# A change to a kernel

A Trainium2 kernel in raw Bass. Each change is traced through the code before it is run; then its result is given, and at the end why.

## The inputs

From the reference program:

~~~python
D_MODEL = 1024
BATCH = 1
SEQ = 256
DEPTH = 2
N_MEM = 256
MIX_HALF = D_MODEL // 2
A_HEADS = 4
A_HEAD_DIM = MIX_HALF // A_HEADS
DILATED_GROUPS = ((128, 1), (512, 4), (2048, 16))
PAD_MULTIPLE = 2048
RG_WIDTH = MIX_HALF
RG_BLOCKS = 4
RG_BLOCK_DIM = RG_WIDTH // RG_BLOCKS
RG_C = 8.0
CONV_WIDTH = 4
POOL_WINDOWS = (2, 4, 8, 16)
POOL_GROUP_DIM = D_MODEL // len(POOL_WINDOWS)
XA_HEADS = 4
XA_HEAD_DIM = D_MODEL // XA_HEADS
D_FF = 4 * D_MODEL
IN_COLS = 3 * MIX_HALF + 2 * RG_WIDTH
N_EVEN = (DEPTH + 1) // 2
N_ODD = DEPTH // 2
EPS = 1e-6
MEM_LEN = 256
HEAD_DIM = 64
N_CONV_GROUPS = 6
CONV_CH = N_CONV_GROUPS * HEAD_DIM
CONV_WIDTH_2 = 31
N_Q_HEADS = 6
N_KV_HEADS = 2
SWA_Q = N_Q_HEADS * HEAD_DIM
SWA_KV = N_KV_HEADS * HEAD_DIM
WINDOW = 128
BLOCK = 128
N_MEM_HEADS = 4
MEM_W = N_MEM_HEADS * HEAD_DIM
D_MIX = CONV_CH + SWA_Q + MEM_W
D_IN = 2 * CONV_CH + SWA_Q + 2 * SWA_KV + MEM_W
D_FF_2 = 2816
ROPE_THETA = 10000.0
_drawn_inputs = setup_inputs
def setup_inputs(seed=0):
    out = dict(first_inputs(seed))
    for name, value in second_inputs(seed + 1).items():
        if name != "x":
            out[name + "_2"] = value
    return out
def setup_inputs(seed=0):
    import zlib
    import numpy as np
    out = dict(_drawn_inputs(seed))
    spreads = {}
    factors = {'mem_norm_g': 8.0,
     'mix_norm_g': 4.711,
     'xattn_norm_g': 8.0,
     'ev_q_norm_g': 8.0,
     'ev_k_norm_g': 8.0,
     'ev_gate_a_b': 8.0,
     'ev_gate_x_b': 8.0,
     'xa_q_norm_g': 8.0,
     'xa_k_norm_g': 8.0,
     'ffn1_norm_2': 5.941,
     'mix_norm_2': 5.474,
     'conv_b_2': 3.491,
     'conv_ln_g_2': 18.051,
     'conv_ln_b_2': 21.975,
     'swa_q_norm_2': 8.0,
     'swa_k_norm_2': 8.0,
     'swa_sinks_2': 32.4,
     'mem_norm_2': 8.0,
     'mem_q_norm_2': 8.0,
     'mem_k_norm_2': 8.0,
     'ffn2_norm_2': 6.538}
    for name, (base, spread) in spreads.items():
        noise = np.random.default_rng([zlib.crc32(name.encode()), seed]).standard_normal(out[name].shape)
        drawn = base * np.exp(spread * noise) if base else spread * noise
        out[name] = __import__('jax').numpy.asarray(drawn.astype(out[name].dtype))
    for name, factor in factors.items():
        out[name] = (out[name] * factor).astype(out[name].dtype)
    return out
~~~

## The kernel

This version passes the check below. Parts that the changes do not touch are left out, as marked.

~~~python
from contextlib import ExitStack
import itertools
import concourse.bass as bass
from concourse import mybir
import numpy as np
F32, F32R, BF16, I32 = mybir.dt.float32, mybir.dt.float32r, mybir.dt.bfloat16, mybir.dt.int32
ACT, ALU, AX = mybir.ActivationFunctionType, mybir.AluOpType, mybir.AxisListType
P = 128
S, D = 256, 1024
NT, KC = S // P, D // P
EPS = 1e-6
UNIT = 2048
SLOTS, LOW_SLOTS = 4, 6
# ... lines 14 to 19 left out
    at, out = 0, {}
# ... lines 21 to 32 left out
CONST, N_CONST = _columns([("ident", P), ("ones", P), ("freq", 32)])
MS, RX, MM, RM, EM, EMM = (slice(a, a + 2) for a in (0, 2, 4, 6, 8, 10))
MSJ, RJ = slice(12, 14), slice(14, 16)
HEADS = 16
SOFT = 48
POSF = slice(80, 82)
WH = 10
W_NM, W_DEN, W_SINK, W_NSINK, W_VAR = 96, 116, 136, 148, slice(154, 156)
VECTOR_STEPS = frozenset(("conv_tap", "decay", "lam_step", "trig_step", "den", "rden", "rowmax", "hsum", "hgain", "rot_sin",
                          "rot_cos", "tap", "oscaled", "inverse", "em", "qgain", "pad", "ypad",
                          "scan_in", "scan", "fold", "joined_gain", "gelu", "qk_gain", "mq_gain", "xnew", "caffine"))
class Marks:
    def __init__(self, nc, ctx, known):
        self.nc, self.ctx, self.known = nc, ctx, known
        self.sems, self.counts, self.values = {}, {}, {}
    def sem(self, name):
        if name not in self.sems:
            self.sems[name] = self.ctx.enter_context(self.nc.semaphore(name))
            self.counts[name] = 0
        return self.sems[name]
    def mark(self, name, *key, n=1):
        signal = "vector_step" if name in VECTOR_STEPS else name
        sem = self.sem(signal)
        self.counts[signal] += n
        assert (name, key) not in self.values, (name, key)
        self.values[name, key] = self.counts[signal]
        return sem, n
    def landed(self, name, *key):
        return self.mark(name, *key, n=16)
    def at(self, name, *key):
        signal = "vector_step" if name in VECTOR_STEPS else name
        return self.sem(signal), self.known[name, key] if self.known else 1
class Buffers:
    def __init__(self, nc, ctx):
        def sb(name, shape, dt=F32):
            return ctx.enter_context(nc.sbuf_tensor(name, shape, dt))
        self.w_hi = sb("w_hi", [P, SLOTS, UNIT], F32R)
        with nc.sbuf_tensor("raw", [P, LOW_SLOTS, UNIT], F32) as came:
            self.came = came
        self.w_lo = sb("w_lo", [P, LOW_SLOTS, UNIT], F32R)
        self.x = sb("x", [P, KC, S])
        self.xT = sb("xT", [P, KC, 2, S], F32R)
        self.memT = sb("memT", [P, KC, 2, S], F32R)
        with nc.sbuf_tensor("arena", [P, 16, 1024], F32) as arena:
# ... lines 77 to 86 stand in the diff
        self.trig = sb("trig", [P, 2, NT, 32])
        self.ident_b = sb("ident_b", [P, P], BF16)
        self.neg_b = sb("neg_b", [P, 2, 512], BF16)
        self.pos_i = sb("pos_i", [P, NT], I32)
        self.pairs = sb("pairs", [P, 3 * 286])
        self.ps = ctx.enter_context(nc.psum_tensor("ps", [P, 8, 512], F32))
    def raw(self, u, cs):
        return self.came[:, u % LOW_SLOTS, cs]
    def lo(self, u, cs):
        return self.w_lo[:, u % LOW_SLOTS, cs]
    def hi(self, u, cs):
        return self.w_hi[:, u % SLOTS, cs]
    def c(self, name):
        return self.cst[:, CONST[name]]
    def g1(self, name):
        return self.sm[:, SMALL[name]]
    def gain(self, name):
        return self.sm[:, SMALL["g_" + name]]
    def lp(self, name):
        return self.par[:, LAYER[name]]
    def slot2(self, a):
        return self.arena[:, a:a + 2, :]
    def flat2(self, a):
        return self.arena[:, a:a + 2, :].rearrange("p a n -> p (a n)")
    def quad(self, a):
        return self.arena[:, a, :].rearrange("p (c n) -> p c n", c=4)
    def half(self, a, j):
        return self.arena[:, a, 512 * j:512 * j + 512]
    def pair(self, bank):
        return self.ps[:, bank, :].rearrange("p (k n) -> p k n", k=2)
    def hid(self, j):
        return self.tmp[:, j, :].rearrange("p (k n) -> p k n", k=2)
    def pb(self, tag):
        return self.arena[:, {"at": 0, "xa": 12, "sw": 7}[tag[:2]], :]
    def ptb(self, tag):
        return self.arena[:, {"at": 1, "xa": 13, "sw": 8}[tag[:2]], :]
    def taps_of(self, block, s, g):
        if block == 2:
            at = P * (2 * s + g)
            return self.tmp.rearrange("p a n -> p (a n)")[:, at:at + P]
        j = 2 * SHARED * block + 2 * (s - SHIFTS + SHARED) + g
        place, at = ((5, P * j) if j < 8 else (15, 512 + P * (j - 8)) if j < 12 else ((j - 12) // 2, 768 + P * (j % 2)))
        return self.arena[:, place, at:at + P]
    def by_head(self, col, heads):
        n = len(heads) if col == W_SINK else WH
        return self.stat[:, col:col + NT * n].rearrange("p (t h) -> p t h", t=NT)[:, :, heads.start:heads.stop]
    def xr(self):
        return self.flat2(0)[:, 0:4 * 259].rearrange("p (c n) -> p c n", c=4)
    def sq(self, c):
        return self.ff[:, 2 + c % 4, :]
    def sq_pair(self, b):
        return self.ff[:, 2 + 2 * (b % 2):4 + 2 * (b % 2), :]
    def acc(self):
        return self.ff[:, 6, :]
    def acc_m(self):
        return self.ff[:, 7, :]
    def factor(self):
        return self.ff[:, 8, :]
    def acc_j(self):
        return self.ff[:, 9, :]
# ... lines 147 to 202 left out
        at, n = t * P * self.tiles(pair, 0), P * self.tiles(pair, t)
# ... lines 204 to 212 left out
        at, dst = b.ps[:, 6:8, 0:390], b.arena[:, 9, 0:768]
    else:
        at, dst = b.ps[:, 2:4, 0:260], b.arena[:, 10, 512:1024]
# ... lines 216 to 226 left out
def shared_sums(b):
    return b.ff[:, 0:2, :]
def by_parity(ap):
    return ap.rearrange("p (n q) -> p q n", q=2)
def tensor_program(nc, b, M):
    pe, ps, at, mark = nc.tensor, b.ps, M.at, M.mark
    ident = b.c("ident")
    def tile(out, u, j, src, k, first, last):
        cs = slice(j * P, j * P + P)
        pe.matmul(out, b.hi(u, cs), src[:, k, 0, :], start=first, stop=False)
        pe.matmul(out, b.lo(u, cs), src[:, k, 0, :], start=False, stop=False)
        return pe.matmul(out, b.hi(u, cs), src[:, k, 1, :], start=False, stop=last)
    def high_part(bank, u, j, src, k, first):
        pe.matmul(ps[:, bank, :].rearrange("p (a n) -> p a n", a=2), b.hi(u, slice(j * P, j * P + P)), src[:, k, :, :],
                  start=first, stop=False)
    def low_part(bank, u, j, src, k, last):
        return pe.matmul(ps[:, bank, 0:S], b.lo(u, slice(j * P, j * P + P)), src[:, k, 0, :], start=False, stop=last)
    def up_unit(u, bank, of=None):
        pe.wait_ge(*at("hi", u))
        if of is None:
# ... lines 247 to 249 left out
            pe.wait_ge(*at("lo", u))
# ... lines 251 to 253 left out
        else:
            for k in range(KC):
# ... lines 256 to 258 left out
                if k == 0:
                    pe.wait_ge(*at("lo", u))
# ... lines 261 to 263 left out
    def head_unit(u, bank, of=None):
        pe.wait_ge(*at("lo", u))
# ... lines 266 to 272 left out
    def rows_part(u, out, t, src, ks, pitch, off, first, last_k):
        ts, n = slice(t * P, t * P + P), out.shape[-1]
        for j, k in enumerate(ks):
            cs = slice(off + j * pitch, off + j * pitch + n)
            h, l = src[:, k, 0, ts], src[:, k, 1, ts]
            pe.matmul(out, h, b.hi(u, cs), start=(first and j == 0), stop=False)
            pe.matmul(out, h, b.lo(u, cs), start=False, stop=False)
            last = pe.matmul(out, l, b.hi(u, cs), start=False, stop=(last_k and j == len(ks) - 1))
        return last
    def rows_units(u0, banks, src, halves, n, per_unit, between=None):
        for i, k in enumerate(range(0, KC, per_unit)):
# ... lines 284 to 286 left out
            pe.wait_ge(*at("lo", u))
# ... lines 288 to 293 left out
    def value_unit(u, bank):
        pe.wait_ge(*at("lo", u))
# ... lines 296 to 298 left out
    def out_projection(u0, f, order, wait_chunk, before=None, first_banks=range(4)):
        for i, ks in enumerate(order):
            u = u0 + i
            pe.wait_ge(*at("lo", u))
            if i < 3:
                for j, k in enumerate(ks):
                    wait_chunk(k)
                    for bk in first_banks if i + j == 0 else range(4):
                        out = b.pair(4 + bk)
                        if before:
                            before(k, bk)
                        for h in range(2):
                            last = tile(out[:, h, :], u, 8 * j + 2 * bk + h, b.xT, k, i + j + h == 0, False)
            else:
                for k in ks:
                    wait_chunk(k)
                for bk in range(4):
                    out = b.pair(4 + bk)
                    for h in range(2):
                        for j, k in enumerate(ks):
                            last = tile(out[:, h, :], u, 8 * j + 2 * bk + h, b.xT, k, False, j == 1 and h == 1)
                    if bk < 3:
                        last.then_inc(*mark("xo", f, bk))
            last.then_inc(*mark("unit", u))
    def column_sums(name, src, bank, at_col=0):
        for t in range(NT):
            last = pe.matmul(ps[:, bank, at_col + t:at_col + t + 1], src[:, t * P:t * P + P], b.c("ones")[:, 0:1],
                             start=True, stop=True)
        last.then_inc(*mark("csum", name))
    def stream_sums(f, bank):
        rest = chunks_left(f)
        pe.wait_ge(*(at("sqsum_x0") if f == "x0" else at("sqsum", f, KC - 1 - len(rest))))
        if rest:
            pe.wait_ge(*at("sq", f, KC - 1))
        srcs = [b.acc()] + [b.sq(c) for c in rest]
        for t in range(NT):
            for n, src in enumerate(srcs):
                last = pe.matmul(ps[:, bank, t:t + 1], src[:, t * P:t * P + P], b.c("ones")[:, 0:1], start=(n == 0),
                                 stop=(n == len(srcs) - 1))
        last.then_inc(*mark("csum", f))
    def memory_sums(tag, bank):
        pe.wait_ge(*at("sqsum_m", tag))
        column_sums(tag, b.acc_m(), bank)
# ... lines 342 to 349 stand in the diff
        return last
    def key_columns(l, pair, banks, order=(0, 1), between=None):
        tag = f"xk{l}{pair}"
        for t in order:
            pe.wait_ge(*at("hrow", tag, t))
            if between and t == order[1]:
                between()
            chunk_transposes(banks[t], b.k_rows(pair)[:, t, :], 4).then_inc(*mark("ctr", tag, t))
    def scores(tag, i, hd, bank):
        masked = hd.get("neg") is not None
        for t in range(NT):
            n = P * seen(tag, t)
            out = ps[:, bank, t * S:t * S + n]
            if masked:
                pe.matmul(out, b.ident_b[:, :], hd["neg"][:, t * S:t * S + n], start=True, stop=False)
            for j, (q, k) in enumerate(zip(hd["q"], hd["k"])):
                last = pe.matmul(out, q[:, t * P:t * P + P], k[:, 0:n], start=(j == 0 and not masked),
                                 stop=(j == len(hd["q"]) - 1))
        last.then_inc(*mark("sc", tag, i))
    def turned(tag, i, bank):
        pb = b.pb(tag)[:, (i % 2) * 512:(i % 2) * 512 + 512].rearrange("p (t n) -> p t n", t=NT)
        pe.wait_ge(*at("pn", tag, i))
        for t in range(NT):
            for mm in range(seen(tag, t)):
                c = turned_column(tag, mm, t)
                last = pe.transpose(ps[:, bank, c:c + P], pb[:, t, mm * P:mm * P + P], ident)
        last.then_inc(*mark("pt", tag, i))
    def product(tag, i, hd, bank):
        ptb = b.ptb(tag)[:, (i % 2) * 512:(i % 2) * 512 + 512]
        pe.wait_ge(*at("ptc", tag, i))
        for cc, (p0, p1, off) in enumerate(hd["place"]):
            for mm in range(NT):
                t0 = mm if tag == "at0" else 0
                c, n = turned_column(tag, mm, t0), S - t0 * P
                last = pe.matmul(ps[p0:p1, bank, off + t0 * P:off + S], hd["v"](mm, cc), ptb[:, c:c + n],
                                 start=(mm == 0), stop=(mm == NT - 1))
        last.then_inc(*mark("pv", tag, i))
    def feed_forward(f, u, gated, after_first, after_second, in_down=None):
# ... lines 388 to 410 left out
        for oc in range(KC):
# ... lines 412 to 417 left out
            while done < per_out:
                run = range(done, min(per_out, done + 16 - at_tile % 16))
                j0 = at_tile % 16 - done
                pe.wait_ge(*at("hi", v))
                if in_one(f, oc):
                    pe.wait_ge(*at("lo", v))
                    for kc in run:
                        last = tile(ps[:, bank, 0:S], v, j0 + kc, b.hT, kc, kc == 0, kc == per_out - 1)
                else:
                    for kc in run:
                        if oc == 0 and kc % 2 == 0:
                            pe.wait_ge(*at("hlo", f, kc // 2))
                        high_part(bank, v, j0 + kc, b.hT, kc, kc == 0)
                    pe.wait_ge(*at("lo", v))
                    for kc in run:
                        last = low_part(bank, v, j0 + kc, b.hT, kc, kc == per_out - 1)
                at_tile += len(run)
                done += len(run)
                if at_tile % 16 == 0:
                    last.then_inc(*mark("unit", v))
                    v += 1
                elif done == per_out:
                    last.then_inc(*mark("oc", f, oc))
            if in_down and oc == 5:
                in_down()
    def nothing():
        pass
    def start_unit(u, bank):
        out = b.pair(bank)
        for half in range(2):
            pe.wait_ge(*at("hi_half", u, half))
            for k in range(4 * half, 4 * half + 4):
                if u == U_XR:
                    pe.wait_ge(*at("xlo", "x0", k))
                for h in range(2):
                    hi = b.hi(u, slice((2 * k + h) * P, (2 * k + h) * P + P))
                    for part in range(2):
                        pe.matmul(out[:, h, :], hi, b.xT[:, k, part, :], start=(k + h + part == 0), stop=False)
            pe.wait_ge(*at("lo_half", u, half))
            for k in range(4 * half, 4 * half + 4):
                for h in range(2):
                    lo = b.lo(u, slice((2 * k + h) * P, (2 * k + h) * P + P))
                    last = pe.matmul(out[:, h, :], lo, b.xT[:, k, 0, :], start=False, stop=(k == KC - 1 and h == 1))
        last.then_inc(*mark("unit", u))
    def idle_zeros(n):
        zeros = b.arena[:, 15, 0:512].bitcast(BF16)
        pe.wait_ge(*at("idle_zeros"))
        for i in range(n):
            pe.matmul(ps[:, 7, :], zeros[:, 0:P], zeros[:, 0:512], start=True, stop=True)
# ... lines 467 to 473 stand in the diff
    head_unit(U_G + 1, 3)
    pe.wait_ge(*at("factor", "x0"))
    def memory_sums_in_0(k):
        if k == 4:
            pe.wait_ge(*at("scaled", "xr", 0))
            memory_sums("mem1", 0)
    rows_units(U_QK, ((4, 5), (6, 7)), b.xT, 2, 512, 2, memory_sums_in_0)
    pe.wait_ge(*at("ms_m", "mem1"))
    pe.wait_ge(*at("conv", 3))
    pe.wait_ge(*at("d_gates"))
    gw = b.par[:, 0:1024].rearrange("p (g n) -> p g n", g=8)
    def gates(g):
        for ch in range(4):
            last = pe.matmul(ps[:, 2 + ch // 2, HALVES[ch % 2]], gw[:, 4 * g + ch, :], b.quad(2)[:, ch, :], start=True,
                             stop=True)
        last.then_inc(*mark("gmm", g))
    pe.wait_ge(*at("scaled", "gate", 1))
    gates(0)
    rows_units(U_V, ((0,), (1,)), b.xT, 1, 512, 4)
    pe.wait_ge(*at("sig", 0))
    gates(1)
    for name, off, bank in (("k", 512, 6), ("q", 0, 4)):
        for t in range(NT):
            pe.wait_ge(*at("hrow", "qk", t))
            if name == "k" and t == 0:
                pe.wait_ge(*at("hrow", "qk", 1))
            chunk_transposes(bank + t, b.slot2(10)[:, t, off:off + 512], 4).then_inc(*mark("ctr", name, t))
    def keys_pair(l, pair, banks):
        rows_units(U_KEYS[l][pair], ((banks[0],), (banks[1],)), b.memT, 1, 512, 4)
    pe.wait_ge(*at("vcopy", "at0", 1))
    keys_pair(0, 0, (0, 1))
    at0 = even_heads(b)
    pe.wait_ge(*at("mask"))
    pe.wait_ge(*at("col", "q", 1))
    pe.wait_ge(*at("kcol", "k", 1))
    scores("at0", 0, at0[0], 4)
    scores("at0", 1, at0[1], 5)
    value_unit(U_VALUES[0][0], 6)
# ... lines 512 to 522 left out
    pe.wait_ge(*at("lo", u))
    for t in range(NT):
        last = rows_part(u, ps[:, 6 + t, :], t, b.memT, [0, 1, 2, 3], 512, 0, True, False)
# ... lines 526 to 528 left out
    pe.wait_ge(*at("lo", u + 1))
    for t in range(NT):
        last = rows_part(u + 1, ps[:, 6 + t, :], t, b.memT, [4, 5, 6, 7], 512, 0, False, True)
# ... lines 532 to 552 left out
        tag, heads, bank, uq = f"xa{l}", cross_heads(l), (2, 3, 0, 1), U_Q[l]
# ... lines 554 to 601 left out
    def spread_in_6(f):
        return lambda: spread(f, 6)
    feed_forward("mlp0", U_FF[0], False, sums_in_6("mlp0"), spread_in_6("mlp0"))
    pe.wait_ge(*at("lo", U_POOL))
    for g in range(4):
        for j in range(2):
            pe.wait_ge(*at("xlo", "mix1", 2 * g + j))
        for t in range(NT):
            ts, out = slice(t * P, t * P + P), ps[:, 2 * t + g // 2, HALVES[g % 2]]
            for j in range(2):
                h, l = b.xT[:, 2 * g + j, 0, ts], b.xT[:, 2 * g + j, 1, ts]
                cs = slice((2 * g + j) * S, (2 * g + j) * S + S)
                pe.matmul(out, h, b.hi(U_POOL, cs), start=(j == 0), stop=False)
                pe.matmul(out, h, b.lo(U_POOL, cs), start=False, stop=False)
                last = pe.matmul(out, l, b.hi(U_POOL, cs), start=False, stop=(j == 1))
# ... lines 617 to 623 left out
        bank, off, g = kc // 2, (kc % 2) * S, kc // 2
        pe.matmul(ps[:, bank, off:off + S], b.slot2(6)[:, 0, kc * P:kc * P + P], am[:, 0, g, :], start=True, stop=False)
        last = pe.matmul(ps[:, bank, off + P:off + S], b.slot2(6)[:, 1, kc * P:kc * P + P], am[:, 1, g, P:S],
                         start=False, stop=True)
# ... lines 628 to 644 left out
    for l in range(2):
# ... lines 646 to 662 left out
        spread(mx, 4)
# ... lines 664 to 671 left out
        pe.wait_ge(*at("lo", u0 + L_MK))
# ... lines 673 to 675 left out
        pe.wait_ge(*at("scaled", f"conv{l}", 2))
# ... lines 677 to 679 left out
        pe.wait_ge(*at("lo", u0 + L_MV))
# ... lines 681 to 694 left out
        def window_turned(i):
            pe.wait_ge(*at("ex", tag, i))
            for side in range(2):
                for t in range(NT):
                    for mm in range(W.tiles(i, t)):
                        c = W.column(i, mm, t)
                        last = pe.transpose(ps[:, 2 * (i % 2) + side, c:c + P], W.p[i % 2][:, t, side, mm * P:mm * P + P], ident)
# ... lines 702 to 741 left out
        def memory_columns(name, rows):
            pe.wait_ge(*at("hrow", f"{name}{l}", 1))
            for t in range(NT):
                for j in range(2):
                    last = pe.transpose(ps[:, 5, (2 * t + j) * P:(2 * t + j + 1) * P], rows[:, t, j * P:(j + 1) * P], ident)
            last.then_inc(*mark("ctr", f"{name}{l}"))
        memory_columns("mk", W.mk_rows)
        def rows_turned(group):
            rows = window_rows(b, group)[1]
            pe.wait_ge(*at("orow", l, group.start))
            for k in range(len(group) // 2):
                bank = 0 if group == MEM else (6, 6, 7)[k]
                for t in range(NT):
                    last = pe.transpose(ps[:, bank, (k % 2) * S + t * P:(k % 2) * S + t * P + P], rows[:, t, k * P:k * P + P],
                                        ident)
# ... lines 757 to 785 left out
        def conv_sums():
            pe.wait_ge(*at("third", l))
            pe.wait_ge(*at("taps", l))
            for k in range(3):
                last = pe.matmul(ps[:, 3, 0:S], b.c("ones"), yc[:, k, :], start=(k == 0), stop=(k == 2))
            last.then_inc(*mark("chsum", l))
        def conv_variance():
            pe.wait_ge(*at("csq", l))
            for t in range(NT):
                for k in range(3):
                    last = pe.matmul(ps[:, 1, t:t + 1], lt[:, k, t * P:t * P + P], b.c("ones")[:, 0:1], start=(k == 0),
                                     stop=(k == 2))
            last.then_inc(*mark("csum", f"conv{l}"))
# ... lines 799 to 803 left out
        def before(k, bk):
# ... lines 805 to 811 left out
            if (k, bk) == (3, 3):
                spread(f"conv{l}", 1)
        out_projection(u0 + L_WO, fb, ((0, 1), (2, 3), (4, 5), (6, 7)), chunk, before, (2, 3, 0, 1))
        feed_forward(fb, u0 + L_FFB, True, sums_in_6(fb), spread_in_6(fb), memory_2(1) if l == 0 else None)
    def output_rows(c):
        pe.wait_ge(*at("xg", c))
        for t in range(NT):
            last = pe.transpose(ps[:, 2 * t + c // 4, (c % 4) * P:(c % 4) * P + P],
                                b.tmp[:, c // 2, (c % 2) * S + t * P:(c % 2) * S + t * P + P], ident)
# ... lines 821 to 824 left out
    for t in range(NT):
        pe.matmul(ps[:, 4, t:t + 1], b.acc()[:, t * P:t * P + P], b.c("ones")[:, 0:1], start=(t == 0), stop=False)
    pe.wait_ge(*at("sq", "out", KC - 1))
    for t in range(NT):
        last = pe.matmul(ps[:, 4, t:t + 1], b.sq(KC - 1)[:, t * P:t * P + P], b.c("ones")[:, 0:1], start=False, stop=(t == 1))
# ... lines 830 to 840 left out
def scalar_program(nc, b, M, d):
    act, ps, at, mark, landed = nc.scalar, b.ps, M.at, M.mark, M.landed
    done_units = [0]
    def highs(upto):
        while done_units[0] <= prepared(upto):
# ... lines 846 to 849 left out
            act.activation(b.hi(u, slice(0, width(u))), b.raw(u, slice(0, width(u))), ACT.Copy).then_inc(*mark("hi", u))
# ... lines 851 to 855 left out
    def x_chunk(f, c):
# ... lines 857 to 865 left out
        if f == "ffn1_1":
# ... lines 867 to 869 left out
            act.activation(b.ff[:, 2 + c % 2, :], b.x[:, c, :], ACT.Square).then_inc(*mark("sq", f, c))
            act.activation(b.ff[:, 4 + c % 2, :], b.x[:, c, :], ACT.Square,
# ... lines 872 to 883 left out
    def factor(f, bank):
        act.wait_ge(*at("spread", f))
        if f == "ffn1_1":
            act.activation(b.ff[:, 1, :], ps[:, bank, S:2 * S], ACT.Copy).then_inc(*mark("factor_j"))
        act.activation(b.factor(), ps[:, bank, 0:S], ACT.Copy).then_inc(*mark("factor", f))
    def second_half(u, tmp, bank, name, j, free=None):
# ... lines 890 to 897 left out
    def summed_squares(tag, srcs, junks, ready, col, heads):
        n = 512 // heads
        for t in range(NT):
            act.wait_ge(*at(*ready[t]))
            for h in range(heads):
                c = col + t * heads + h
# ... lines 904 to 906 left out
    def exponentials(tag, i, bank, factors=None, sink=None):
# ... lines 908 to 950 left out
    def feed_forward(f, u, gated, nxt, spare=None):
# ... lines 952 to 976 left out
        for dn, oc in enumerate(down_ends(gated)):
            v = u + (2 * n if gated else n) + dn
            if oc is not None:
                if not in_one(f, oc):
# ... lines 981 to 983 left out
                    act.activation(b.ff[:, 0, :], ps[:, 4 + oc % 4, S:2 * S], ACT.Copy).then_inc(*mark("ohalf", f, oc))
# ... lines 985 to 996 left out
    for half in range(2):
# ... lines 998 to 1002 left out
        act.activation(b.hi(0, cs), b.raw(0, cs), ACT.Copy).then_inc(*mark("hi_half", U_XR, half))
        if half == 0:
            act.dma_start(b.cst[:, :], d["const"]).then_inc(*landed("d_ident"))
    for half in range(2):
        cs = slice(1024 * half, 1024 * half + 1024)
        act.wait_ge(*at(f"d_second{half}"))
        act.activation(b.hi(1, cs), b.raw(1, cs), ACT.Copy).then_inc(*mark("hi_half", U_XR + 1, half))
# ... lines 1010 to 1028 left out
    act.wait_ge(*at("d_ident"))
    act.activation(b.ident_b[:, :], b.c("ident"), ACT.Copy)
# ... lines 1031 to 1061 left out
    for t in range(NT):
        act.activation(b.arena[:, 7, t * 512:t * 512 + 512], ps[:, t, :], ACT.Copy,
                       scale=b.stat[:, RX][:, t:t + 1]).then_inc(*mark("vcopy", "at0", t))
# ... lines 1065 to 1114 left out
        tag, uq, uo, bank = f"xa{l}", U_Q[l], U_O[l], (2, 3, 0, 1)
# ... lines 1116 to 1154 left out
    def rotary(i):
        act.wait_ge(*at("trig_arg", i))
        act.activation(b.trig[:, i, :, :].rearrange("p a n -> p (a n)"), b.ff[:, 7, 128:192],
# ... lines 1158 to 1165 left out
    for t in range(NT):
        act.activation(b.slot2(6)[:, t, :].rearrange("p (a n) -> p a n", a=2), ps[:, 2 * t:2 * t + 2, :], ACT.Copy,
                       scale=b.stat[:, RX][:, t:t + 1]).then_inc(*mark("zrow", t))
# ... lines 1169 to 1204 left out
    for l in range(2):
# ... lines 1206 to 1224 left out
        act.wait_ge(*at("scaled", f"conv{l}", 2))
# ... lines 1226 to 1240 left out
        for t, bank in enumerate((7, 4)):
            act.wait_ge(*at("tile0", u0 + L_MQ + 1) if t == 0 else at("unit", u0 + L_MQ + 1))
            act.activation(W.v[:, t, :, 0:64], ps[:, bank, 256:384].rearrange("p (h c) -> p h c", h=2), ACT.Copy,
                           scale=b.stat[:, RX][:, t:t + 1]).then_inc(*mark("vcopy", f"sw{l}", t))
# ... lines 1245 to 1351 left out
    for t in range(NT):
        act.activation(b.tmp[:, 4 + 2 * t, :], ps[:, 2 * t, :], ACT.Copy,
                       scale=b.stat[:, RX][:, t:t + 1]).then_inc(*mark("done_left", t))
    act.wait_ge(*at("done_left", 1))
    act.dma_start(d["out"][P:2 * P, 0:512], b.tmp[:, 6, :]).then_inc(*landed("d_out_b"))
def vector_program(nc, b, M, d):
    dve, ps, at, mark = nc.vector, b.ps, M.at, M.mark
    done_units = [1]
    def lows(upto):
        while done_units[0] <= prepared(upto):
            u = done_units[0]
            done_units[0] += 1
            cs = slice(0, width(u))
            dve.wait_ge(*at("hi", u))
            dve.tensor_tensor(b.lo(u, cs), b.raw(u, cs), b.hi(u, cs).bitcast(F32), ALU.subtract).then_inc(*mark("lo", u))
    def gain_of(f):
        return b.g1("g_joined") if f == "ffn1_1" else b.gain(f)
    def x_low(f, c):
        dve.wait_ge(*at("xhi", f, c))
        dve.scalar_tensor_tensor(b.xT[:, c, 1, :], b.x[:, c, :], gain_of(f)[:, c:c + 1], b.xT[:, c, 0, :].bitcast(F32),
                                 ALU.mult, ALU.subtract).then_inc(*mark("xlo", f, c))
    def x_pairs(f, u0):
        def add(bk):
            dve.wait_ge(*(at("xo", f, bk) if bk < 3 else at("unit", u0 + 3)))
            xs = b.x[:, 2 * bk:2 * bk + 2, :]
            dve.tensor_tensor(xs, b.pair(4 + bk), xs, ALU.add).then_inc(*mark("xadd", f, 2 * bk + 1))
        def low(bk):
            x_low(f, 2 * bk)
            x_low(f, 2 * bk + 1)
        add(0)
        add(1)
        low(0)
        add(2)
        low(1)
        add(3)
        low(2)
        low(3)
    def mean(f, bank):
        dve.wait_ge(*at("csum", f))
        dve.tensor_scalar(b.stat[:, EM], ps[:, bank, 0:2], EPS / D, EPS * EPS, ALU.mult, ALU.add).then_inc(*mark("em", f))
        dve.tensor_scalar(b.stat[:, MS], ps[:, bank, 0:2], 1.0 / D, EPS, ALU.mult, ALU.add).then_inc(*mark("ms", f))
    def memory_mean(tag, bank):
# ... lines 1394 to 1399 stand in the diff
            dve.reciprocal(b.stat[:, RX], b.stat[:, MS]).then_inc(*mark("inverse", f))
# ... lines 1401 to 1412 stand in the diff
        dve.tensor_tensor(dst, ps[:, bank:bank + 2, 0:S], tmp, ALU.add).then_inc(*mark(label, *(
            (name, j) if label != "u32" else (name[:-1], j))))
    def wide_factor(n):
        return b.factor().unsqueeze(1).broadcast_to([P, n, S])
    def scaled(dst, name, j, u, bank, of):
        dve.wait_ge(*at("factor", of))
        dve.wait_ge(*at("unit", u))
        dve.tensor_tensor(dst, b.pair(bank), wide_factor(2), ALU.mult).then_inc(*mark("scaled", name, j))
    def memory_low(tag, src, c):
        dve.wait_ge(*at("mhi", tag, c))
        dve.scalar_tensor_tensor(b.memT[:, c, 1, :], src[:, c, :], b.gain(tag)[:, c:c + 1], b.memT[:, c, 0, :].bitcast(F32),
                                 ALU.mult, ALU.subtract).then_inc(*mark("mlo", tag, c))
    def chunk_sum(tag, sq, dst, done):
        dve.tensor_tensor(sq[:, 0:4, :], sq[:, 0:4, :], sq[:, 4:8, :], ALU.add).then_inc(*mark("fold", tag, 0))
        dve.wait_ge(*at("fold", tag, 0))
        dve.tensor_tensor(sq[:, 0:2, :], sq[:, 0:2, :], sq[:, 2:4, :], ALU.add).then_inc(*mark("fold", tag, 1))
        dve.wait_ge(*at("fold", tag, 1))
        dve.tensor_tensor(dst, sq[:, 0, :], sq[:, 1, :], ALU.add).then_inc(*done)
    def memory_squares(tag, sq):
        dve.wait_ge(*at("msq", tag))
        chunk_sum(tag, sq, b.acc_m(), mark("sqsum_m", tag))
    def head_norms(tag, dsts, srcs, junks, heads, width, col, em, em_ready, gain_row=None, between=None, summed=False):
        def hv(ap):
            return ap.rearrange("p (h c) -> p h c", h=heads)
        dve.wait_ge(*at(*em_ready))
        for t in range(NT):
            ss = b.stat[:, col + t * heads:col + (t + 1) * heads]
            dve.wait_ge(*at("hsq", tag, t))
            if not summed:
                dve.tensor_reduce(ss, hv(junks[t]), AX.X, ALU.add).then_inc(*mark("hsum", tag, t))
                dve.wait_ge(*at("hsum", tag, t))
            dve.tensor_scalar(ss, ss, 1.0 / width, b.stat[:, em][:, t:t + 1], ALU.mult, ALU.add).then_inc(*mark("hms", tag, t))
        if between:
            between()
        for t in range(NT):
            dve.wait_ge(*at("hroot", tag, t))
            ss = b.stat[:, col + t * heads:col + (t + 1) * heads]
            dve.tensor_tensor(hv(dsts[t]), hv(srcs[t]), ss.unsqueeze(2).broadcast_to([P, heads, width]),
                              ALU.mult).then_inc(*mark("hrow", tag, t))
# ... lines 1452 to 1458 left out
    def largest(tag, i, bank, sink=None):
# ... lines 1460 to 1495 left out
    def head_low(tag, i, ks, bank):
        n = ks.stop - ks.start
        dve.wait_ge(*at("ohi", tag, i))
        dve.tensor_tensor(b.xT[:, ks, 1, :], ps[:, bank, 0:n * S].rearrange("p (k n) -> p k n", k=n),
                          b.xT[:, ks, 0, :].bitcast(F32), ALU.subtract).then_inc(*mark("olo", tag, i))
    def feed_forward(f, u, gated, nxt, spare=None, in_up=None):
        n = FF2_UPS if gated else FF1_UPS
        for j in range(n):
# ... lines 1504 to 1542 left out
            dve.tensor_tensor(b.hT[:, 2 * j:2 * j + 2, 1, :], h32, b.hT[:, 2 * j:2 * j + 2, 0, :].bitcast(F32),
                              ALU.subtract).then_inc(*mark("hlo", f, j))
            if gated:
                lows(v + 4)
            if in_up:
                in_up(j)
        s = b.ff[:, 1, :]
        for dn, oc in enumerate(down_ends(gated)):
            v = u + (2 * n if gated else n) + dn
            if oc is not None:
                if in_one(f, oc):
                    dve.wait_ge(*out_ready(M, f, u, gated, oc))
                    dve.wait_ge(*at("xadd", nxt, oc - 1))
                    dve.tensor_tensor(s, ps[:, 4 + oc % 4, 0:S], b.factor(), ALU.mult).then_inc(*mark("oscaled", f, oc))
                else:
                    dve.wait_ge(*at("ohalf", f, oc))
                    dve.tensor_tensor(s, ps[:, 4 + oc % 4, 0:S], b.ff[:, 0, :], ALU.add).then_inc(*mark("osum", f, oc))
                    dve.wait_ge(*at("osum", f, oc))
                    dve.tensor_tensor(s, s, b.factor(), ALU.mult).then_inc(*mark("oscaled", f, oc))
                dve.wait_ge(*at("oscaled", f, oc))
                xs = b.x[:, oc, :]
                dve.scalar_tensor_tensor(xs, s, 0.5 if gated else 1.0, xs, ALU.mult, ALU.add).then_inc(*mark("xadd", nxt, oc))
                if oc == KC - 1 and nxt != "out":
                    x_low(nxt, oc)
            lows(v + 3)
            if oc is not None and oc < KC - 1 and nxt != "out":
                x_low(nxt, oc)
            if spare:
                spare(dn)
    dve.wait_ge(*at("d_small"))
    for half in range(2):
        for c in range(4 * half, 4 * half + 4):
            x_low("x0", c)
        cs = slice(1024 * half, 1024 * half + 1024)
        dve.wait_ge(*at("hi_half", U_XR, half))
        dve.tensor_tensor(b.lo(0, cs), b.raw(0, cs), b.hi(0, cs).bitcast(F32),
                          ALU.subtract).then_inc(*mark("lo_half", U_XR, half))
    for half in range(2):
        cs = slice(1024 * half, 1024 * half + 1024)
        dve.wait_ge(*at("hi_half", U_XR + 1, half))
# ... lines 1583 to 1588 stand in the diff
    lows(2)
    dve.memset(b.xr()[:, :, 0:3], 0.0).then_inc(*mark("pad"))
    raw1, sq1 = b.raw_mem(None)
    xr_in, gate4 = b.xr()[:, :, 3:259], b.quad(8)
    lows(3)
    mean("x0", 4)
    diagonal("x0")
    for c in range(4):
        memory_low("mem1", raw1, c)
    lows(4)
    for c in range(4, KC):
        memory_low("mem1", raw1, c)
    for j in range(2):
        scaled(xr_in[:, 2 * j:2 * j + 2, :], "xr", j, U_XR + j, j, "x0")
    lows(5)
    memory_squares("mem1", sq1)
    dve.wait_ge(*at("scaled", "xr", 1))
    dve.wait_ge(*at("pad"))
    cw = b.g1("conv_w")
    def even_conv(ch):
        xc = b.quad(2)[:, ch, :]
        dve.tensor_scalar(xc, b.xr()[:, ch, 0:S], cw[:, ch:ch + 1], b.g1("conv_b")[:, ch:ch + 1], ALU.mult,
                          ALU.add).then_inc(*mark("conv_tap", ch, 0))
        for j in range(1, 4):
            dve.wait_ge(*at("conv_tap", ch, j - 1))
            i = dve.scalar_tensor_tensor(xc, b.xr()[:, ch, j:j + S], cw[:, 4 * j + ch:4 * j + ch + 1], xc, ALU.mult,
                                         ALU.add)
            i.then_inc(*(mark("conv", ch) if j == 3 else mark("conv_tap", ch, j)))
    even_conv(0)
    lows(6)
    lam, ab, ee, zz, neg = b.g1("lam"), b.rg[:, 1, :], b.rg[:, 2, :], b.rg[:, 3, :], b.rg[:, 0, :]
    dve.tensor_scalar(neg, lam, -1.0, None, ALU.mult).then_inc(*mark("lam_step", "neg"))
    dve.wait_ge(*at("lam_step", "neg"))
    dve.tensor_tensor(ab, lam, neg, ALU.max).then_inc(*mark("lam", "abs"))
    for j in range(2):
        scaled(gate4[:, 2 * j:2 * j + 2, :], "gate", j, U_G + j, 2 + j, "x0")
    lows(7)
    memory_mean("mem1", 0)
    gate, gtmp = b.arena[:, 8, :], b.arena[:, 9, :]
# ... lines 1628 to 1650 left out
    for t in range(NT):
        dve.wait_ge(*at("ctr", "q", t))
        dve.tensor_scalar(b.quad(6)[:, :, t * P:t * P + P], ps[:, 4 + t, :].rearrange("p (k n) -> p k n", k=4),
                          b.g1("ev_q")[:, 0:1], None, ALU.mult).then_inc(*mark("col", "q", t))
# ... lines 1655 to 1685 left out
    dve.tensor_tensor(b.xT[:, 0:4, 1, :], b.quad(8), b.xT[:, 0:4, 0, :].bitcast(F32), ALU.subtract).then_inc(*mark("ylo"))
# ... lines 1687 to 1692 left out
        tag, uq, uo, bank = f"xa{l}", U_Q[l], U_O[l], (2, 3, 0, 1)
# ... lines 1694 to 1742 left out
    ang, kk, red, posf = b.ff[:, 7, 0:64], b.ff[:, 7, 64:128], b.ff[:, 7, 128:192], b.stat[:, POSF]
# ... lines 1744 to 1804 left out
    for l in range(2):
# ... lines 1806 to 1810 left out
        def stream_normed(j):
# ... lines 1812 to 1814 left out
            for c in range(4 * j - 4, 4 * j):
                dve.scalar_tensor_tensor(b.x[:, c, :], b.x[:, c, :], b.gain("final_0")[:, c:c + 1], b.ff[:, 1, :], ALU.mult,
# ... lines 1817 to 1824 left out
        def conv_scaled(j):
            dve.wait_ge(*at("factor", mx))
            dve.wait_ge(*at("unit", u0 + L_CONV + j))
            dve.tensor_tensor(z6[:, 2 * j:2 * j + 2, :], b.pair(j), wide_factor(2),
                              ALU.mult).then_inc(*mark("scaled", f"conv{l}", j))
# ... lines 1830 to 1875 left out
        dve.tensor_tensor(x1, r3, r2, ALU.subtract)
# ... lines 1877 to 1908 left out
                dve.tensor_tensor(den, sums, b.by_head(W_SINK, SWA), ALU.add).then_inc(*mark("den", tag, 0))
                dve.wait_ge(*at("den", tag, 0))
            dve.reciprocal(den, den if group == SWA else sums).then_inc(*mark("rden", tag, group.start))
            dve.wait_ge(*at("rden", tag, group.start))
            for t in range(NT):
                o = dve.tensor_tensor(dst[:, t, :].rearrange("p (h c) -> p h c", h=n), src[:, t, :, 0:64],
                                      den[:, t, :].unsqueeze(2).broadcast_to([P, n, 64]), ALU.mult)
            o.then_inc(*mark("orow", l, group.start))
        def row_lows(group):
            dve.wait_ge(*at("ohi", tag, group.start))
            parts = ((slice(3, 5), b.pair(0)),) if group == MEM else ((slice(0, 2), b.pair(6)), (slice(2, 3), ps[:, 7:8, 0:S]))
            for ks, src in parts:
                o = dve.tensor_tensor(b.xT[:, ks, 1, :], src, b.xT[:, ks, 0, :].bitcast(F32), ALU.subtract)
            o.then_inc(*mark("olo", tag, group.start))
        lows(u0 + L_MQ + 4)
        run_taps(12)
        soft(2)
        run_taps(9)
        soft(3)
        sink_arguments()
        lows(u0 + L_MK + 3)
        run_taps(5)
        soft(4)
        normalized_rows(SWA)
        run_taps(4)
        lows(u0 + L_MV + 3)
        run_taps(3)
        row_lows(SWA)
        run_taps(2)
        normalized_rows(MEM)
        run_taps(2 * VECTOR_TAPS)
        dve.wait_ge(*at("second", l))
        for ch in range(2):
            dve.wait_ge(*at("tap", l, VECTOR_TAPS - 1, ch))
        dve.tensor_tensor(yc[:, 0:2, :], yc[:, 0:2, :], shared_sums(b), ALU.add).then_inc(*mark("taps", l))
        row_lows(MEM)
        dve.wait_ge(*at("chsum", l))
        dve.scalar_tensor_tensor(yc, ps[:, 3, 0:S].unsqueeze(1).broadcast_to([P, 3, S]), -1.0 / 384, yc, ALU.mult,
                                 ALU.add).then_inc(*mark("centred", l))
# ... lines 1948 to 1956 stand in the diff
            dve.tensor_tensor(yc[:, k, :], yc[:, k, :], ps[:, 1, 0:S], ALU.mult).then_inc(*mark("cnormed", l, k))
        for k in range(3):
            dve.wait_ge(*at("cnormed", l, k))
            dve.tensor_scalar(ya[:, k, :], yc[:, k, :], b.lp("ln_g")[:, k:k + 1], b.lp("ln_b")[:, k:k + 1],
                              ALU.mult, ALU.add).then_inc(*mark("caffine", l, k))
        def conv_gate(k):
            dve.wait_ge(*at("caffine", l, k))
            dve.wait_ge(*at("csg", l, k))
            dve.tensor_tensor(ya[:, k, :], ya[:, k, :], lt[:, k, :], ALU.mult).then_inc(*mark("conv_gate", l, k))
        def conv_low(k):
            dve.wait_ge(*at("ychi", l, k))
            dve.tensor_tensor(b.xT[:, 5 + k, 1, :], ya[:, k, :], b.xT[:, 5 + k, 0, :].bitcast(F32),
                              ALU.subtract).then_inc(*mark("yclo", l, k))
        conv_gate(0)
        conv_gate(1)
        conv_low(0)
        conv_gate(2)
        conv_low(1)
        conv_low(2)
        lows(u0 + L_WO + 4)
        x_pairs(fb, u0 + L_WO)
        lows(u0 + L_WO + 6)
        feed_forward(fb, u0 + L_FFB, True, "ffn1_1" if l == 0 else "out", memory_in_down(1) if l == 0 else None)
    dve.wait_ge(*at("csum", "out"))
    dve.tensor_scalar(b.stat[:, MS], ps[:, 4, 0:2], 1.0 / D, EPS, ALU.mult, ALU.add).then_inc(*mark("ms", "out"))
    dve.wait_ge(*at("root", "out"))
    dve.wait_ge(*at("yrows", KC - 1))
    for t in range(NT):
        dve.tensor_scalar(b.tmp[:, 5 + 2 * t, :], ps[:, 2 * t + 1, :], b.stat[:, RX][:, t:t + 1], None,
                          ALU.mult).then_inc(*mark("done_right", t))
def gpsimd_program(nc, b, M):
    pool, at, mark = nc.gpsimd, M.at, M.mark
    def power(dst, src, n, done):
        pool.tensor_tensor(dst, src, b.mhalf[:, 0:n], ALU.pow).then_inc(*done)
    def root(f):
        pool.wait_ge(*at("ms", f))
        power(b.stat[:, RX], b.stat[:, MS], 2, mark("root", f))
    def memory_root(tag):
        pool.wait_ge(*at("ms_m", tag))
        power(b.stat[:, RM], b.stat[:, MM], 2, mark("root", tag))
    def head_roots(tag, col, heads):
        for t in range(NT):
            pool.wait_ge(*at("hms", tag, t))
            ss = b.stat[:, col + t * heads:col + (t + 1) * heads]
# ... lines 2001 to 2018 left out
    def joined_sums():
        f = "ffn1_1"
        for c in range(KC):
            for name, acc, src, done in (("sq", b.acc(), b.ff[:, 2 + c % 2, :], mark("sqsum", f, c)),
                                         ("sq_j", b.acc_j(), b.ff[:, 4 + c % 2, :], mark("sqsum_j", c))):
# ... lines 2024 to 2058 left out
    pool.wait_ge(*at("conv", 3))
# ... lines 2060 to 2072 left out
    for l in range(2):
# ... lines 2074 to 2079 left out
        if l:
            pool.wait_ge(*at("ms", fa))
            power(b.stat[:, RJ], b.stat[:, MS], 2, mark("root", "joined"))
            pool.wait_ge(*at("ms_j"))
            power(b.stat[:, RX], b.stat[:, MSJ], 2, mark("root", fa))
# ... lines 2085 to 2089 left out
        for ones in (W.v, W.mv):
            fill = pool.memset(ones[:, :, :, 64:65], 1.0)
# ... lines 2092 to 2096 left out
        power(b.stat[:, W_VAR], b.stat[:, W_VAR], 2, mark("root", f"conv{l}"))
# ... lines 2098 to 2102 left out
    sp, at, landed = nc.sync, M.at, M.landed
# ... lines 2104 to 2152 left out
def _layout(i):
# ... lines 2154 to 2228 left out
    const = np.zeros((P, N_CONST), np.float32)
    put(const, CONST, "ident", np.eye(P))
    put(const, CONST, "ones", 1.0)
    freq = np.float32(10000.0) ** (-np.arange(0, 64, 2, dtype=np.float32) / np.float32(64))
    put(const, CONST, "freq", freq)
# ... lines 2234 to 2260 left out
~~~

## The check

Each version is built for the chip and then run in the instruction-level simulator with its race detector on. The run must end, and the outputs must be finite and agree with the reference within bounds. A version can fail by a data race, a semaphore race, a deadlock, NaN or inf, wrong values, a read of memory that it has not written, or a refusal by the build. The simulator fills memory that was never written with NaN and refuses most reads of bytes that still belong to an earlier tile.

## Change 1, to the kernel above

~~~diff
--- before.py
+++ after.py
@@ -77,10 +77,15 @@
             self.arena = arena
         self.hT = sb("hT", [P, 32, 2, S], F32R)
         self.tmp = sb("tmp", [P, 8, 512])
-        self.ff = sb("ff", [P, 10, S])
+        with nc.sbuf_tensor("ff", [P, 10, S], F32) as ff:
+            self.ff = ff
+        self.ff_r = sb("ff_r", [P, 10, S], F32R)
+        self.diag = self.ff_r[:, 2:6, :].rearrange("p (a n) s -> p a n s", a=2)
         self.par = sb("par", [P, 1024])
         self.sm = sb("sm", [P, N_SMALL])
-        self.cst = sb("cst", [P, N_CONST])
+        with nc.sbuf_tensor("cst", [P, N_CONST], F32) as cst:
+            self.cst = cst
+        self.cst_r = sb("cst_r", [P, N_CONST], F32R)
         self.stat = sb("stat", [P, 156])
         self.mhalf = sb("mhalf", [P, 8])
         self.rg = sb("rg", [P, 8, 4])
@@ -342,8 +347,10 @@
     def spread(f, bank):
         pe.wait_ge(*at("diag", f))
         n = 2 if f == "ffn1_1" else 1
-        pe.matmul(ps[:, bank, 0:n * S], b.c("ones"), b.ff[:, 2:2 + n, :].rearrange("p a n -> p (a n)"), start=True,
-                  stop=True).then_inc(*mark("spread", f))
+        for part in range(2):
+            last = pe.matmul(ps[:, bank, 0:n * S], b.cst_r[:, CONST["ones"]], b.diag[:, part, 0:n, :].rearrange("p a n -> p (a n)"),
+                             start=(part == 0), stop=(part == 1))
+        last.then_inc(*mark("spread", f))
     def chunk_transposes(bank, rows, n):
         for j in range(n):
             last = pe.transpose(ps[:, bank, j * P:j * P + P], rows[:, j * P:(j + 1) * P], ident)
@@ -467,7 +474,7 @@
     idle_zeros(20)
     start_unit(U_XR, 0)
     start_unit(U_XR + 1, 1)
-    pe.wait_ge(*at("d_ident"))
+    pe.wait_ge(*at("ones"))
     stream_sums("x0", 4)
     head_unit(U_G, 2)
     spread("x0", 4)
@@ -1394,6 +1401,15 @@
         dve.wait_ge(*at("csum", tag))
         dve.tensor_scalar(b.stat[:, EMM], ps[:, bank, 0:2], EPS / D, EPS * EPS, ALU.mult, ALU.add)
         dve.tensor_scalar(b.stat[:, MM], ps[:, bank, 0:2], 1.0 / D, EPS, ALU.mult, ALU.add).then_inc(*mark("ms_m", tag))
+    def split_diagonal(f, a, col):
+        for t in range(NT):
+            hi = b.diag[:, 0, a, t * P:t * P + P]
+            dve.tensor_scalar(hi, b.c("ident"), b.stat[:, col][:, t:t + 1], None, ALU.mult).then_inc(*mark("diag_hi", f, a, t))
+        for t in range(NT):
+            hi, lo = (b.diag[:, part, a, t * P:t * P + P] for part in range(2))
+            dve.wait_ge(*at("diag_hi", f, a, t))
+            i = dve.scalar_tensor_tensor(lo, b.c("ident"), b.stat[:, col][:, t:t + 1], hi.bitcast(F32), ALU.mult, ALU.subtract)
+        return i
     def diagonal(f, squared=False):
         if squared:
             dve.wait_ge(*at("ms", f))
@@ -1401,12 +1417,10 @@
             dve.wait_ge(*at("inverse", f))
         else:
             dve.wait_ge(*at("root", f))
-        for t in range(NT):
-            i = dve.tensor_scalar(b.ff[:, 2, t * P:t * P + P], b.c("ident"), b.stat[:, RX][:, t:t + 1], None, ALU.mult)
+        i = split_diagonal(f, 0, RX)
         if f == "ffn1_1":
             dve.wait_ge(*at("root", "joined"))
-            for t in range(NT):
-                i = dve.tensor_scalar(b.ff[:, 3, t * P:t * P + P], b.c("ident"), b.stat[:, RJ][:, t:t + 1], None, ALU.mult)
+            i = split_diagonal(f, 1, RJ)
         i.then_inc(*mark("diag", f))
     def halves_sum(dst, tmp, bank, label, name, j):
         dve.wait_ge(*at("half", name, j))
@@ -1583,6 +1597,8 @@
         dve.tensor_tensor(b.lo(1, cs), b.raw(1, cs), b.hi(1, cs).bitcast(F32),
                           ALU.subtract).then_inc(*mark("lo_half", U_XR + 1, half))
     done_units[0] = 2
+    dve.wait_ge(*at("d_ident"))
+    dve.tensor_copy(b.cst_r[:, CONST["ones"]], b.c("ones")).then_inc(*mark("ones"))
     dve.wait_ge(*at("xsq", 0))
     dve.wait_ge(*at("xsq", 1))
     chunk_sum("x0", b.flat2(12).rearrange("p (k n) -> p k n", k=KC), b.acc(), mark("sqsum_x0"))
@@ -1948,9 +1964,7 @@
         dve.wait_ge(*at("csum", f"conv{l}"))
         dve.tensor_scalar(b.stat[:, W_VAR], ps[:, 1, 0:2], 1.0 / 384, EPS, ALU.mult, ALU.add).then_inc(*mark("cms", l))
         dve.wait_ge(*at("root", f"conv{l}"))
-        for t in range(NT):
-            g = dve.tensor_scalar(b.ff[:, 2, t * P:t * P + P], b.c("ident"), b.stat[:, W_VAR][:, t:t + 1], None, ALU.mult)
-        g.then_inc(*mark("diag", f"conv{l}"))
+        split_diagonal(f"conv{l}", 0, W_VAR).then_inc(*mark("diag", f"conv{l}"))
         lows(u0 + L_WO + 3)
         dve.wait_ge(*at("spread", f"conv{l}"))
         for k in range(3):
~~~

### Trace

1. The hunks in order.
- Hunk 1: `ff` is allocated in a `with` block that closes at once, so `ff_r` (F32R, [P, 10, 256]) takes the same bytes. `diag` views `ff_r[:, 2:6, :]` as [part 2, n 2, s]. `cst` and `cst_r` are aliased the same way.
- Hunk 2: `spread` becomes two accumulating F32R matmuls, with lhsT `cst_r` "ones" and rhs `diag[:, part, 0:n, :]`. The mark sits on the last.
- Hunk 3: TensorE waits on "ones" in place of "d_ident".
- Hunk 4: new `split_diagonal` writes hi and lo on VectorE, with a new semaphore "diag_hi".
- Hunk 5: `diagonal` calls it with a = 0 (RX) and, for "ffn1_1", a = 1 (RJ).
- Hunk 6: VectorE waits on "d_ident", copies "ones" into `cst_r` and marks "ones".
- Hunk 7: the conv diagonal uses `split_diagonal` with W_VAR.

2. Space and aliasing. The freed `ff` (10 × 256 × 4 = 10240 bytes) is reused by `ff_r` of equal size, and `cst` by `cst_r` (288 × 4 = 1152 bytes). This is the `raw`/`w_lo` idiom, where `lows` writes `b.lo` over `b.raw` at the same slot index. SBUF does not grow. Semaphores grow by two, "diag_hi" and "ones".

3. Row map of `diag`. The flat row is 2 + 2·part + n: hi a=0 is row 2, hi a=1 is row 3, lo a=0 is row 4, lo a=1 is row 5. Before, the diagonal touched row 2, plus row 3 for "ffn1_1". Row 4 is new for every call and row 5 for "ffn1_1".

4. `spread` shapes. For n = 1 the rhs is [128, 256]. For n = 2 it is rows 2–3, then rows 4–5, each contiguous at 512 columns, which is one bank. Part 0 has `start=True` and part 1 accumulates on the same columns. The Trainium skill, PSUM — Partial Sum Buffer, says matmuls complete in program order, so the mark on `last` covers both. Every rhs byte is written under `ff_r`: t = 0 and 1 cover columns 0:128 and 128:256.

5. Values. hi = ident × r, rounded on the F32R write, and lo = ident × r − hi. The product ones.T @ hi + ones.T @ lo gives r per column. This matches the `x_low` form, including `.bitcast(F32)` on the second input. The scalar pointers are fp32 SBUF columns of `stat`, which is legal.

6. Waits inside `split_diagonal`. The keys (f, a, t) are unique per call. For "x0" the hi writes mark 1 and 2. The lo write for t = 0 waits ≥ 1 and for t = 1 waits ≥ 2. All increments come from one engine in order. "diag" rides on the last lo write, as it rode on the last of two writes before.

7. The ones copy. It reads `cst[:, 128:256]` and writes the same bytes under `cst_r`, after `dve.wait_ge(*at("d_ident"))`. TensorE's first printed use of constants is `stream_sums("x0", 4)`, after `pe.wait_ge(*at("ones"))`. That wait follows the landed DMA through VectorE, so the removed "d_ident" wait is implied. ScalarE's `ident_b` copy reads columns 0:128, which are disjoint. Does a cycle form? The DMA issues on ScalarE after "hi_half" 0, with no printed dependence on TensorE. `start_unit` needs "lo_half", which VectorE issues before its new wait. No cycle forms. Later reads of `b.c("ones")` under the name `cst` see bytes rewritten as `cst_r` with the value 1.0. The printed check does not state how raw aliases are tracked.

8. Who else uses row 4? `sq(c)` is `ff[:, 2 + c % 4]`, so chunks 0 and 4 use row 2, chunks 1 and 5 row 3, chunks 2 and 6 row 4, chunks 3 and 7 row 5. Could the lo write overrun a pending reader of the squares? The chain is: the diagonal waits "root" or "ms", `root` waits "ms", `mean` waits "csum", and `stream_sums` waits `at("sqsum", f, KC - 1 - len(rest))` and `at("sq", f, KC - 1)`, then reads the remaining `sq(c)` on TensorE. All squares of f are therefore written and consumed before "csum". For "ffn1_1", rows 4 and 5 hold the joined squares read by `joined_sums`, which marks "sqsum_j".

9. "ffn1_1" in detail. a = 0 runs after `dve.wait_ge(*at("root", f))`, or "ms" if squared, and writes rows 2 and 4. On GpSimd the `power` with `mark("root", fa)` follows `pool.wait_ge(*at("ms_j"))`, which by its name derives from sums over `acc_j`. That would order all reads of rows 4 and 5 first. The producer of "ms_j" and the call's `squared` flag are left out. a = 1 writes row 5 after both roots.

10. Could the next stream's squares hit row 4 or 5 while `spread` still reads it? ScalarE `factor(f)` waits "spread", and the squares of the next stream need "xadd". In VectorE `feed_forward` that follows `b.factor()` multiplies, so it comes after "factor". For "x0" `scaled`, and for "mix_0" and "mix_1" `conv_scaled`, waits "factor" well before the output projection. The main streams close on these waits.

11. The conv diagonal is the tight place. It writes row 4 after `at("root", f"conv{l}")`. Rows 0:2 are `shared_sums`, already read at "taps". The definitions of `yc`, `lt` and `ya` are left out; whether any sits in `ff` row 4 cannot be read. `spread(f"conv{l}", 1)` runs at `(k, bk) == (3, 3)` inside `out_projection`. The squares of fb follow "xadd", which waits "xo", a later TensorE matmul. In-order completion closes that write-after-read.

12. The earlier reader before each diagonal. The previous `spread` read rows 2 and 4 on TensorE. The next diagonal follows a later "csum", also on TensorE, so the order holds. Does the TensorE read of `b.sq(c)` or GpSimd's read see bytes last written as `ff_r`? ScalarE rewrites them under `ff` first, on "sq".

13. Build legality. Both matmul operands are F32R and both were written by VectorE with F32R outputs, which is why the ones copy exists. The same bytes also serve as fp32 operands in `column_sums` under `cst`, and DMA or ScalarE writes fp32 into them under the other name. `raw`/`w_lo` has that structure. The Trainium skill does not say whether the builder checks across aliases.

14. Weighing. No printed line gives a certain fault. The riskiest new access is the lo write into rows 4 and 5, which the squares share. `pe.wait_ge(*at("sq", f, KC - 1))` and the "sqsum" wait ahead of "csum" close it for ordinary streams. `pool.wait_ge(*at("ms_j"))` appears to close it for "ffn1_1". A possible data race on row 4 from omitted code ranks first among the risks. A stale-owner read of "ones" under `cst` ranks second. The forecast is a pass.

Verdict before the run: it passes the check (chance of passing: 72 in 100).

### Result

The version read memory that it had not written, or went out of bounds.

~~~text
RuntimeError: Attempt to read data for sbuf tensor cst (id: 19) accessed memory that's potentially conflicting with
  - cst_r (line 68, 
~~~

## Trying a fix

Steps 7 and 14 raised this risk but left it open. The message says a read through `cst` (id 19) meets bytes now held by `cst_r`; line 68 belongs to `cst_r`, and the text is cut there. `dve.tensor_copy(b.cst_r[:, CONST["ones"]], b.c("ones"))` hands columns 128:256 to `cst_r`. TensorE waits for "ones", then `stream_sums("x0", 4)` reads `b.c("ones")[:, 0:1]` through `cst`, which nothing rewrites. `raw` is loaded again before each new read, and the printed squares rewrite `ff`. Later sums and `conv_sums` repeat the slip. Readers need the new owner's name: changing `c` covers them all without extra SBUF, while the copy keeps its `cst` source. "ident" and "freq" stay in `cst`.

~~~diff
--- before.py
+++ after.py
@@ -103,4 +103,6 @@
         return self.w_hi[:, u % SLOTS, cs]
     def c(self, name):
+        if name == "ones":
+            return self.cst_r[:, CONST[name]].bitcast(F32)
         return self.cst[:, CONST[name]]
     def g1(self, name):
@@ -1599,5 +1601,5 @@
     done_units[0] = 2
     dve.wait_ge(*at("d_ident"))
-    dve.tensor_copy(b.cst_r[:, CONST["ones"]], b.c("ones")).then_inc(*mark("ones"))
+    dve.tensor_copy(b.cst_r[:, CONST["ones"]], b.cst[:, CONST["ones"]]).then_inc(*mark("ones"))
     dve.wait_ge(*at("xsq", 0))
     dve.wait_ge(*at("xsq", 1))
~~~

Every printed sum then reads ones through `cst_r`, after TensorE's wait on "ones", and the value 1.0 is unchanged by rounding. The bitcast form is already used on `b.hi`, and no bytes or semaphores are added. Two risks remain: a left-out reader of ones before the copy, and a left-out user of `ff` rows 4 or 5 that meets bytes now written as `ff_r`. Neither shows in the printed lines, so a pass is likelier. Chance of passing: 77 in 100.

The patched version passed the check.

The run confirms that reading ones through `cst_r` is accepted, and the forecast risk on `ff` rows 4 and 5 raised no fault; the patched version was not run on a chip. The patch only quiets the check: addresses, values and order stay the same. It gives up nothing of the change. The two hunks were tested together. That `raw` "is loaded again before each new read" was a guess at left-out loads.

## Why change 1 failed

The check's rule decides: it refuses most reads, under one tensor's name, of bytes that another tensor on the same addresses wrote last. Before the change `cst` had no alias, so TensorE read ones under the name that the DMA wrote. The read is ordered by "ones" and the bytes hold 1.0 either way, so the code indicates that only the checker objects.

The trace in hindsight. Step 7 reached the place and dropped it with "The printed check does not state how raw aliases are tracked". The check does say that it refuses most reads of bytes that still belong to an earlier tile, which shows that it tracks who owns bytes, and `stream_sums` follows the wait on "ones" on every schedule. Step 13 wrote "`raw`/`w_lo` has that structure", which is false: `lows` reads `b.raw` and writes `b.lo`, after which the printed matmuls read those bytes as `b.lo`, and no printed line reads them as `raw` before the slot is loaded again. Step 14 wrote "No printed line gives a certain fault", which is false: `stream_sums` is printed. It ranked this certain read below a possible race on row 4. The patched version keeps the row 4 and 5 writes of `split_diagonal`, and the simulator raised no race there.

To carry over. When a change puts a second tensor on the bytes of a first and writes through the new name, list every later read of those columns and check that each uses the name that wrote them last, including reads through helpers such as `c(name)`.
